# A change to a kernel

A Trainium2 kernel in Tile. Each change is traced through the code before it is run; then its result is given, and at the end why.

## The inputs

From the reference program:

~~~python
D_MODEL = 1024
BATCH = 1
SEQ = 2048
DEPTH = 1
GRID_W = 64
ATTN_HEADS = 8
HEAD_DIM = 64
ATTN_WIDTH = ATTN_HEADS * HEAD_DIM
WIN_ROWS = 8
WIN_COLS = 16
Q_COLS = 16
BAND_COLS = 2 * WIN_COLS
CONV_WIDTH = D_MODEL - ATTN_WIDTH
CONV_K = 31
IN_WIDTH = 3 * ATTN_WIDTH + 2 * CONV_WIDTH
N_EXPERTS = 16
EC_CAPACITY_FACTOR = 2
EXPERT_FF = 2048
NORM_EPS = 1e-6
kernel_name = "hybrid_natten_conformer_ec_moe_encoder"
_drawn_inputs = setup_inputs
def setup_inputs(seed: int = 0) -> dict:
    key = jax.random.key(seed)
    ks = jax.random.split(key, 20)
    f32 = jnp.float32
    nrm = lambda k, shape, scale: jax.random.normal(k, shape, f32) * scale
    gain = lambda k, shape: 1.0 + 0.02 * jax.random.normal(k, shape, f32)
    return {
        "x": jax.random.normal(ks[0], (BATCH, SEQ, D_MODEL), f32),
        "norm1_g": gain(ks[1], (DEPTH, D_MODEL)),
        "w_in": nrm(ks[2], (DEPTH, D_MODEL, IN_WIDTH), D_MODEL ** -0.5),
        "rpb": nrm(ks[3], (DEPTH, ATTN_HEADS, 2 * WIN_ROWS - 1, 2 * WIN_COLS - 1), 0.02),
        "conv_w": nrm(ks[4], (DEPTH, CONV_K, CONV_WIDTH), CONV_K ** -0.5),
        "conv_b": nrm(ks[5], (DEPTH, CONV_WIDTH), 0.02),
        "conv_ln_g": gain(ks[6], (DEPTH, CONV_WIDTH)),
        "conv_ln_b": nrm(ks[7], (DEPTH, CONV_WIDTH), 0.02),
        "attn_out_g": gain(ks[8], (DEPTH, ATTN_WIDTH)),
        "conv_out_g": gain(ks[9], (DEPTH, CONV_WIDTH)),
        "w_out": nrm(ks[10], (DEPTH, D_MODEL, D_MODEL), (2 * DEPTH * D_MODEL) ** -0.5),
        "norm2_g": gain(ks[11], (DEPTH, D_MODEL)),
        "w_router": nrm(ks[12], (DEPTH, D_MODEL, N_EXPERTS), D_MODEL ** -0.5),
        "w_gate": nrm(ks[13], (DEPTH, N_EXPERTS, D_MODEL, EXPERT_FF), D_MODEL ** -0.5),
        "w_up": nrm(ks[14], (DEPTH, N_EXPERTS, D_MODEL, EXPERT_FF), D_MODEL ** -0.5),
        "w_down": nrm(ks[15], (DEPTH, N_EXPERTS, EXPERT_FF, D_MODEL), (2 * DEPTH * EXPERT_FF) ** -0.5),
        "final_g": gain(ks[16], (D_MODEL,)),
    }
def setup_inputs(seed=0):
    import zlib
    import numpy as np
    out = dict(_drawn_inputs(seed))
    spreads = {}
    factors = {'norm1_g': 2.822,
     'rpb': 5.79,
     'conv_b': 3.305,
     'conv_ln_g': 4.918,
     'conv_ln_b': 5.644,
     'attn_out_g': 5.829,
     'conv_out_g': 5.747,
     'norm2_g': 5.831,
     'final_g': 2.859}
    for name, (base, spread) in spreads.items():
        noise = np.random.default_rng([zlib.crc32(name.encode()), seed]).standard_normal(out[name].shape)
        drawn = base * np.exp(spread * noise) if base else spread * noise
        out[name] = __import__('jax').numpy.asarray(drawn.astype(out[name].dtype))
    for name, factor in factors.items():
        out[name] = (out[name] * factor).astype(out[name].dtype)
    return out
~~~

## The kernel

This version passes the check below.

~~~python
from contextlib import ExitStack
import concourse.bass as bass
import concourse.tile as tile
from concourse import bass_utils, mybir
from concourse.masks import make_identity
from concourse._compat import with_exitstack
F32 = mybir.dt.float32
F32R = mybir.dt.float32r
BF16 = mybir.dt.bfloat16
I32 = mybir.dt.int32
AF = mybir.ActivationFunctionType
ALU = mybir.AluOpType
AX = mybir.AxisListType
P = 128
T = 2048
D = 1024
H = 8
E = 16
FF = 2048
CAP = 256
EPS = 1e-6
NEG = -1.0e30
BIG = 1024.0
EULER = 2.718281828459045
N_SLOTS = 22
PT_DVE = 2
POOL_LO = 1
LAG = 12
RG = [(0, 0, 12), (1, 4, 16), (1, 12, 16), (2, 20, 12)]
RV_ROWS = [12, 16, 12]
CB = [(0, 0, 24), (1, 8, 32), (1, 24, 32), (2, 40, 24)]
CV_COLS = [24, 32, 24]
TB_OFF = [0, 1920, 960]
TB_W = 3200
V_AT = [0, 16, 24, 8]
PV_G1, PV_CW, PV_CB, PV_OG = 0, 8, 132, 136
PV_N = 144
C_ONES, C_TRI, C_IOTA, C_BASE, C_AUX = 0, 128, 256, 512, 528
C_N = 528 + 32
@with_exitstack
def kernel_body(
    ctx: ExitStack,
    tc: tile.TileContext,
    x: bass.AP,
    xT: bass.AP,
    w_in: bass.AP,
    tb: bass.AP,
    pv: bass.AP,
    rows: bass.AP,
    w_router: bass.AP,
    w_out: bass.AP,
    w_gate: bass.AP,
    w_up: bass.AP,
    w_down: bass.AP,
    cst: bass.AP,
    out: bass.AP,
    dbg=None,
):
    nc = tc.nc
    dbg = dbg or {}
    ctx.enter_context(tc.manual_schedule())
    const = ctx.enter_context(tc.tile_pool(name="const", bufs=1))
    dram = ctx.enter_context(tc.tile_pool(name="dram", bufs=1, space=bass.MemoryType.DRAM))
    psum = ctx.enter_context(tc.tile_pool(name="psum", bufs=8, space=bass.MemoryType.PSUM))
    tiny = ctx.enter_context(tc.tile_pool(name="tiny", bufs=4))
    sm = ctx.enter_context(tc.tile_pool(name="sm", bufs=8))
    big = ctx.enter_context(tc.tile_pool(name="big", bufs=N_SLOTS))
    counter = [0]
    def uid(s):
        counter[0] += 1
        return f"{s}{counter[0]}"
    def slot(shape, dt=F32):
        return big.tile(shape, dt, tag="s", name=uid("s"))
    def e2(shape, dt=F32):
        return sm.tile(shape, dt, tag="e2", name=uid("e"))
    def col(n=1, dt=F32, tag="c"):
        return tiny.tile([P, n], dt, tag=f"{tag}{n}", name=uid("c"))
    def bank(shape, dt=F32):
        return psum.tile(shape, dt, tag="b", name=uid("b"))
    pe = [None]
    def mm(o, l, r, start, stop):
        pe[0] = nc.tensor.matmul(o, l, r, start=start, stop=stop)
    def tr(o, i, idt):
        pe[0] = nc.tensor.transpose(o, i, idt)
    def load(dst, src):
        i = nc.sync.dma_start(dst, src)
        tc.add_manual_dep(
            i.ins, pe[0].ins.name, mybir.DependencyInfo(mybir.DependencyClass.Sync, mybir.DependencyReason.DATA),
            reason="load order",
        )
    def mm3(o, lh, ll, rh, rl, start, stop):
        mm(o, lh, rh, start, False)
        mm(o, lh, rl, False, False)
        mm(o, ll, rh, False, stop)
    def split(hi, lo, src):
        nc.scalar.activation(hi, src, AF.Copy)
        nc.vector.tensor_tensor(lo, src, hi.bitcast(F32), op=ALU.subtract)
    ident = const.tile([P, P], F32, name="ident")
    make_identity(nc, ident)
    pv_sb = const.tile([P, PV_N], F32, tag="pv", name="pv_sb")
    nc.sync.dma_start(pv_sb, pv)
    ones = const.tile([P, 2], F32, name="ones")
    nc.vector.memset(ones, 1.0)
    nhalf = const.tile([P, 8], F32, name="nhalf")
    nc.gpsimd.memset(nhalf, -0.5)
    euler = const.tile([P, E], F32, name="euler")
    nc.gpsimd.memset(euler, EULER)
    def rsqrt_mean(ss, n, k=1):
        a = col(k)
        nc.vector.tensor_scalar(a, ss, 1.0 / n, EPS, op0=ALU.mult, op1=ALU.add)
        r = col(k)
        nc.gpsimd.tensor_tensor(out=r, in0=a, in1=nhalf[:, :k], op=ALU.pow)
        return r
    qh_scr = dram.tile([H * 64, T], F32R, name="qh_scr")
    ql_scr = dram.tile([H * 64, T], F32R, name="ql_scr")
    kh_scr = dram.tile([H * 64, T], F32R, name="kh_scr")
    kl_scr = dram.tile([H * 64, T], F32R, name="kl_scr")
    v_scr = dram.tile([H, 4, 64, 8, 64], F32, name="v_scr")
    dw_scr = dram.tile([4, P, 4, 512], F32, name="dw_scr")
    y_scr = dram.tile([4, P, 4, 512], F32, name="y_scr")
    acc = dram.tile([T, D], F32, name="acc")
    h2_scr = dram.tile([T, D], F32, name="h2_scr")
    hT = []
    def load_xT(c):
        ts_ = []
        for dh in range(2):
            t = slot([P, 4, 512])
            nc.sync.dma_start(
                t, xT[dh * 512 : (dh + 1) * 512, c * 512 : (c + 1) * 512].rearrange("(a p) t -> p a t", p=P)
            )
            ts_.append(t)
        return ts_
    def load_x(c):
        ts_ = []
        for hf in range(2):
            t = slot([P, 2, D])
            r0 = c * 512 + hf * 256
            nc.sync.dma_start(t, x[r0 : r0 + 256, :].rearrange("(a p) d -> p a d", p=P))
            ts_.append(t)
        return ts_
    def norm_scale(xs):
        ms = col(4, tag="ms")
        for j in range(4):
            t = xs[j // 2][:, j % 2, :]
            nc.scalar.activation(t, t, AF.Square, accum_out=ms[:, j : j + 1])
        return rsqrt_mean(ms, D, 4)
    def spread(r):
        rb = bank([P, 512])
        for j in range(4):
            tr(rb[:, j * P : (j + 1) * P], r[:, j : j + 1].to_broadcast([P, P]), ident)
        return rb
    def norm_apply(c, xt, rb):
        parts = [(slot([P, 4, 512], F32R), slot([P, 4, 512], F32R)) for _ in xt]
        def rest(k):
            dh, bs = k // 2, slice(2 * (k % 2), 2 * (k % 2) + 2)
            hi, lo = parts[dh]
            eng = nc.gpsimd if k == POOL_LO and c else nc.vector
            eng.tensor_tensor(out=lo[:, bs], in0=xt[dh][:, bs], in1=hi[:, bs].bitcast(F32), op=ALU.subtract)
        for k in range(4):
            dh, b = divmod(k, 2)
            v = xt[dh]
            for a in range(2 * b, 2 * b + 2):
                g = pv_sb[:, PV_G1 + dh * 4 + a : PV_G1 + dh * 4 + a + 1]
                nc.vector.scalar_tensor_tensor(v[:, a, :], v[:, a, :], g, rb, op0=ALU.mult, op1=ALU.mult)
            bs = slice(2 * b, 2 * b + 2)
            nc.scalar.activation(parts[dh][0][:, bs], v[:, bs], AF.Copy)
            if k:
                rest(k - 1)
        rest(3)
        hT.append(parts)
    def load_w(*cols):
        raw = const.tile([P, 8, 256], F32, tag="ab", name=uid("raw"))
        n = 256 // len(cols)
        for s, f0 in enumerate(cols):
            nc.sync.dma_start(
                raw[:, :, s * n : (s + 1) * n], w_in[:, f0 : f0 + n].rearrange("(d p) f -> p d f", p=P)
            )
        return raw
    def split_w(raw, s, eng=None):
        w = slot([P, 2, 8, P], F32R)
        v = raw[:, :, s * P : (s + 1) * P]
        nc.scalar.activation(w[:, 0], v, AF.Copy)
        (eng or nc.gpsimd).tensor_tensor(out=w[:, 1], in0=v, in1=w[:, 0].bitcast(F32), op=ALU.subtract)
        return w
    def proj(ps, w, c, permute=False):
        for d in range(8):
            rh, rl = hT[c][d // 4][0][:, d % 4, :], hT[c][d // 4][1][:, d % 4, :]
            if permute:
                rh = rh.rearrange("p (r b c) -> p b r c", r=8, b=4)
                rl = rl.rearrange("p (r b c) -> p b r c", r=8, b=4)
            mm3(ps, w[:, 0, d, :], w[:, 1, d, :], rh, rl, d == 0, d == 7)
    fill, later = [], []
    now, credit = [0], [0.0]
    def pump(t):
        now[0] += t
        credit[0] += t
        while fill and credit[0] >= fill[0][0]:
            cost, f = fill.pop(0)
            credit[0] -= cost
            f()
        if not fill:
            credit[0] = 0.0
        while later and later[0][0] <= now[0]:
            later.pop(0)[1]()
    def conv_block(i, u, parts):
        a = slot([P, T])
        tap_w = lambda k: pv_sb[:, PV_CW + i * 31 + k : PV_CW + i * 31 + k + 1]
        def first(s, e):
            nc.vector.tensor_scalar(
                a[:, s:e], u[:, s:e], tap_w(15), pv_sb[:, PV_CB + i : PV_CB + i + 1], op0=ALU.mult, op1=ALU.add
            )
        def tap(k, s, e):
            sh = k - 15
            s, e = max(s, -sh), min(e, T - max(0, sh))
            nc.vector.scalar_tensor_tensor(
                a[:, s:e], u[:, s + sh : e + sh], tap_w(k), a[:, s:e], op0=ALU.mult, op1=ALU.add
            )
        def to_tokens(b):
            ps = bank([P, 4, P])
            for j in range(4):
                tr(ps[:, j, :], a[:, (b * 4 + j) * P : (b * 4 + j + 1) * P], ident)
            st = e2([P, 4, P])
            nc.scalar.activation(st, ps, AF.Copy)
            nc.scalar.dma_start(dw_scr[b, :, :, i * P : (i + 1) * P], st)
        def finish():
            for b in range(4):
                later.append((now[0] + LAG + 4 * b, lambda b=b: to_tokens(b)))
        def steps(s, e):
            cost = 0.07 + (e - s) / 938
            q = [(cost / 2, lambda: first(s, e))]
            return q + [(cost, lambda k=k: tap(k, s, e)) for k in range(31) if k != 15]
        qs = [steps(s, e) for s, e in parts]
        qs[-1].append((0, finish))
        return qs
    def a_or_g(w, c):
        ps = bank([P, 512])
        proj(ps, w, c)
        return ps
    def gate_a(i, u, wa, wg, c, between=None):
        pg = a_or_g(wg, c)
        sg = e2([P, 512])
        nc.scalar.activation(sg, pg, AF.Sigmoid)
        if between:
            between()
        pa = a_or_g(wa, c)
        nc.vector.tensor_tensor(u[:, c * 512 : (c + 1) * 512], pa, sg, op=ALU.mult)
    def q_part(b, w, c):
        ps = bank([P, 512])
        proj(ps, w, c, permute=True)
        hi, lo = e2([P, 512], F32R), e2([P, 512], F32R)
        nc.scalar.activation(hi, ps, AF.Copy, scale=0.125)
        nc.vector.scalar_tensor_tensor(lo, ps, 0.125, hi.bitcast(F32), op0=ALU.mult, op1=ALU.subtract)
        cs = slice(c * 512, (c + 1) * 512)
        nc.sync.dma_start(qh_scr[b * P : (b + 1) * P, cs].bitcast(F32), hi.bitcast(F32))
        nc.sync.dma_start(ql_scr[b * P : (b + 1) * P, cs].bitcast(F32), lo.bitcast(F32))
    def k_part(b, w, c):
        ps = bank([P, 512])
        proj(ps, w, c)
        hi, lo = e2([P, 512], F32R), e2([P, 512], F32R)
        split(hi, lo, ps)
        cs = slice(c * 512, (c + 1) * 512)
        nc.sync.dma_start(kh_scr[b * P : (b + 1) * P, cs].bitcast(F32), hi.bitcast(F32))
        nc.sync.dma_start(kl_scr[b * P : (b + 1) * P, cs].bitcast(F32), lo.bitcast(F32))
    def v_part(hh, wh, wl, t):
        c, j = divmod(t, 4)
        ps = bank([P, 256])
        for d in range(8):
            lh = hT[c][d // 4][0][:, d % 4, j * P : (j + 1) * P]
            ll = hT[c][d // 4][1][:, d % 4, j * P : (j + 1) * P]
            mm3(ps, lh, ll, wh[:, d, :], wl[:, d, :], d == 0, d == 7)
        st = e2([P, 4, 64])
        nc.scalar.activation(st, ps.rearrange("p (h d) -> p h d", h=4), AF.Copy)
        r0 = 2 * (t % 2)
        nc.scalar.dma_start(
            v_scr[hh * 4 : (hh + 1) * 4, r0 : r0 + 2, :, t // 2, :].rearrange("h r c d -> (r c) h d"), st
        )
    heads = {}
    tbs = {}
    def load_qk(h):
        qt = slot([P, T], F32R)
        hs = slice(h * 64, (h + 1) * 64)
        for scr, o in ((qh_scr, (h % 2) * 64), (ql_scr, (1 - h % 2) * 64)):
            load(qt[o : o + 64].bitcast(F32), scr[hs].bitcast(F32))
        kh = slot([P, T], F32R)
        load(kh.bitcast(F32), kh_scr[hs].bitcast(F32).unsqueeze(0).to_broadcast([2, 64, T]))
        heads[h] = [qt, kh, None, None]
    def load_kl(h):
        if h % 2 == 0:
            kl = slot([P, T], F32R)
            load(kl.bitcast(F32), kl_scr[h * 64 : (h + 2) * 64, :].bitcast(F32))
        else:
            kl = heads[h - 1][2]
        heads[h][2] = kl
    def load_v(h):
        vt = slot([P, 32, 64])
        for cb, (_, c0, ncol) in enumerate(CB):
            load(vt[: 4 * ncol, V_AT[cb] : V_AT[cb] + 8, :], v_scr[h, :, c0 : c0 + ncol])
        heads[h][3] = vt
    def load_tb(h):
        for k, (o, w) in enumerate(((0, TB_OFF[1]), (TB_OFF[1], TB_W - TB_OFF[1]))):
            t = slot([P, w])
            load(t, tb[h, :, o : o + w])
            tbs[h, k] = t
    jobs = [("a", 1), ("q", 2), ("q", 3), ("a", 2), ("k", 0), ("k", 1), ("a", 3), ("k", 2), ("k", 3), ("v", 0), ("v", 1)]
    ws, raws = {}, {}
    def fetch(n):
        kind, i = jobs[n]
        if kind == "a":
            raws[n] = load_w(2048 + i * P, 1536 + i * P)
        elif kind == "v":
            raws[n] = load_w(1024 + i * 256)
        elif i % 2 == 0:
            raws[n] = raws[n + 1] = load_w(512 * (kind == "k") + i * P)
    def prepare(n):
        kind, i = jobs[n]
        raw = raws.pop(n)
        if kind == "v":
            wh, wl = slot([P, 8, 256], F32R), slot([P, 8, 256], F32R)
            nc.scalar.activation(wh, raw, AF.Copy)
            nc.gpsimd.tensor_tensor(out=wl, in0=raw, in1=wh.bitcast(F32), op=ALU.subtract)
            ws[n] = (wh, wl)
        elif kind == "a":
            ws[n] = [split_w(raw, 0), split_w(raw, 1)]
        else:
            ws[n] = [split_w(raw, i % 2)]
    xs, xts = {}, {}
    xs[0] = load_x(0)
    raw = load_w(2048, 1536)
    xts[0] = load_xT(0)
    xs[1], xts[1] = load_x(1), load_xT(1)
    r = norm_scale(xs[0])
    rb = spread(r)
    wg, wa = split_w(raw, 0, nc.vector), split_w(raw, 1, nc.vector)
    norm_apply(0, xts[0], rb)
    raw = load_w(0)
    xs[2], xts[2] = load_x(2), load_xT(2)
    wq = [split_w(raw, s) for s in range(2)]
    u = slot([P, T])
    conv = conv_block(0, u, [(0, 1024 - 15), (1024 - 15, T)])
    for c in range(4):
        if c < 3:
            r = norm_scale(xs[c + 1])
        gate_a(0, u, wa, wg, c)
        if c < 3:
            rb = spread(r)
            norm_apply(c + 1, xts[c + 1], rb)
            if c == 0:
                xs[3], xts[3] = load_x(3), load_xT(3)
        if c == 1 or c == 3:
            fill += conv.pop(0)
        if c == 2:
            fetch(0)
        if c == 3:
            prepare(0)
        for b in range(2):
            q_part(b, wq[b], c)
        pump((0, 0, 8, 16)[c])
    for n, (kind, i) in enumerate(jobs):
        if n + 1 < len(jobs):
            fetch(n + 1)
        w = ws.pop(n)
        if kind == "a":
            u = slot([P, T])
        for c in range(4):
            if c == 2 and n + 1 < len(jobs):
                prepare(n + 1)
            if kind == "a":
                gate_a(i, u, w[1], w[0], c)
                pump(9.4)
            elif kind == "v":
                if i == 1 and c == 3:
                    break
                for t in range(4):
                    v_part(i, *w, c * 4 + t)
                    pump(2.5)
                if i == 1:
                    if c == 0:
                        load_qk(0)
                        load_kl(0)
                    elif c == 1:
                        load_tb(0)
                        load_v(0)
            else:
                (q_part if kind == "q" else k_part)(i, w[0], c)
                pump(4.4)
        if kind == "a":
            fill += conv_block(i, u, [(0, T)])[0]
    attn = [slot([P, 4, 512]) for _ in range(4)]
    ys, ymv, wo = {}, {}, {}
    def conv_load(c):
        ys[c] = slot([P, 4, 512])
        ymv[c] = col(8, tag="mv")
        load(ys[c], dw_scr[c])
    def conv_stats(c, t):
        bst = col(6, tag="bs")
        nc.vector.bn_stats(bst, ys[c][:, t])
        nc.vector.bn_aggr(ymv[c][:, 2 * t : 2 * t + 2], bst)
    def conv_rstd(c):
        ymv[c, "r"] = rsqrt_mean(ymv[c].rearrange("p (r k) -> p r k", k=2)[:, :, 1], 1.0, 4)
    def conv_norm(c, t):
        y = ys[c][:, t]
        nc.vector.tensor_scalar(
            y, y, ymv[c][:, 2 * t : 2 * t + 1], ymv[c, "r"][:, t : t + 1], op0=ALU.subtract, op1=ALU.mult
        )
        nc.gpsimd.tensor_tensor(out=y, in0=y, in1=ln_gb[:, 0], op=ALU.mult)
        nc.gpsimd.tensor_tensor(out=y, in0=y, in1=ln_gb[:, 1], op=ALU.add)
    def conv_store(c):
        nc.gpsimd.dma_start(y_scr[c], ys[c])
    def wo_load(b):
        raw = slot([P, 2, D])
        load(raw, w_out[b * 256 : (b + 1) * 256, :].rearrange("(e p) f -> p e f", p=P))
        wo[b] = [None, None, raw]
    def wo_lead(b, s, k):
        if wo[b][0] is None:
            wo[b][0:2] = slot([P, 2, D], F32R), slot([P, 2, D], F32R)
        hi, lo, raw = (v[:, s, k * 512 : (k + 1) * 512] for v in wo[b])
        nc.scalar.activation(hi, raw, AF.Copy, scale=pv_sb[:, PV_OG + b * 2 + s : PV_OG + b * 2 + s + 1])
    def wo_rest(b, s, k):
        hi, lo, raw = (v[:, s, k * 512 : (k + 1) * 512] for v in wo[b])
        g = pv_sb[:, PV_OG + b * 2 + s : PV_OG + b * 2 + s + 1]
        nc.vector.scalar_tensor_tensor(lo, raw, g, hi.bitcast(F32), op0=ALU.mult, op1=ALU.subtract)
    tiles = [(h, rg, cb) for h in range(H) for rg in range(4) for cb in range(4)]
    st_p, st_pt, sums, outs = {}, {}, {}, {}
    asq, ara = {}, {}
    def scores(i):
        h, rg, cb = tiles[i]
        cv, c0, ncol = CB[cb]
        rv, r0, nr = RG[rg]
        if cb == 0:
            sums[h, rg] = (col(4, tag="nm"), col(4, tag="rs"))
        bt = tbs[h, cv % 2]
        boff = TB_OFF[cv] % TB_OFF[1] + sum(RV_ROWS[:rv]) * ncol
        n = nr * ncol
        qt, kh, kl, vt = heads[h]
        off = (h % 2) * 64
        qs = slice((rg * 4 + cb) * P, (rg * 4 + cb + 1) * P)
        ps = bank([P, 512])
        khv = kh.rearrange("p (r c) -> p r c", c=64)[:, r0 : r0 + nr, c0 : c0 + ncol]
        klv = kl.rearrange("p (r c) -> p r c", c=64)[off : off + 64, r0 : r0 + nr, c0 : c0 + ncol]
        mm(ps[:, :n], qt[:, qs], khv, True, False)
        mm(ps[:, :n], qt[off : off + 64, qs], klv, False, True)
        nm, rs_ = sums[h, rg]
        s = e2([P, 512])
        nc.vector.tensor_tensor_reduce(
            out=s[:, :n], in0=ps[:, :n], in1=bt[:, boff : boff + n], scale=-1.0, scalar=3.0e38,
            op0=ALU.add, op1=ALU.min, accum_out=nm[:, cb : cb + 1],
        )
        nc.scalar.activation(
            s[:, :n], s[:, :n], AF.Exp, bias=nm[:, cb : cb + 1], scale=-1.0, accum_out=rs_[:, cb : cb + 1]
        )
        st_p[i] = s
    def transposes(i):
        h, rg, cb = tiles[i]
        nk = 4 * CB[cb][2]
        nch = RG[rg][2] // 4
        s = st_p.pop(i)
        ps = bank([P, 512])
        for c in range(nch):
            tr(ps[:nk, c * P : (c + 1) * P], s[:, c * nk : (c + 1) * nk], ident)
        pt = e2([P, 512])
        if i % 5 < PT_DVE:
            nc.vector.tensor_copy(pt[:nk, : nch * P], ps[:nk, : nch * P])
        else:
            nc.scalar.activation(pt[:nk, : nch * P], ps[:nk, : nch * P], AF.Copy)
        st_pt[i] = pt
    def values(i):
        h, rg, cb = tiles[i]
        nk = 4 * CB[cb][2]
        rc0, nch = RG[rg][1] // 4, RG[rg][2] // 4
        pt = st_pt.pop(i)
        vt = heads[h][3]
        if cb == 0:
            outs[h, rg] = bank([P, 4, P])
        o = outs[h, rg]
        for c in range(nch):
            at = V_AT[cb] + rc0 + c
            w = 2 if at < 31 else 1
            mm(
                o[:, cb, 0 : w * 64], pt[:nk, c * P : (c + 1) * P], vt[:nk, at : at + w, :],
                c == 0, c == nch - 1,
            )
        if cb == 3:
            ri = col(4, tag="ri")
            nc.vector.reciprocal(ri, sums[h, rg][1])
            nc.vector.tensor_tensor(
                attn[rg][:, :, h * 64 : (h + 1) * 64], o[:, :, 0:64], ri[:, :].unsqueeze(2).to_broadcast([P, 4, 64]), op=ALU.mult
            )
    def attn_sumsq(rg, cb):
        if cb == 0:
            asq[rg] = col(4, tag="as")
        junk = e2([P, 512])
        nc.scalar.activation(junk, attn[rg][:, cb], AF.Square, accum_out=asq[rg][:, cb : cb + 1])
    def attn_rms(rg):
        ara[rg] = rsqrt_mean(asq[rg], 512, 4)
    def attn_scale(rg, cb):
        nc.vector.tensor_scalar(attn[rg][:, cb], attn[rg][:, cb], ara[rg][:, cb : cb + 1], None, op0=ALU.mult)
    gains = const.tile([P, 2 * D], F32, tag="ab", name="gains")
    nc.scalar.dma_start(gains, rows[0:2048].partition_broadcast(P))
    ln_gb, g2 = gains[:, 0:D].rearrange("p (a d) -> p a d", a=2), gains[:, D : 2 * D]
    wr = const.tile([P, 8, E], F32, name="wr")
    nc.scalar.dma_start(wr, w_router.rearrange("p (d e) -> p d e", d=8))
    aff = const.tile([P, 16, E], F32, name="aff")
    ma, mc, ym, yr, xm, hts, r2s, exs = {}, {}, {}, {}, {}, {}, {}, {}
    def stage_x(t):
        xm[t] = slot([P, 2, D])
        nc.sync.dma_start(xm[t][:, 0], x[t * P : (t + 1) * P, :])
    def stage_y(t):
        ym[t] = e2([P, 512])
        nc.sync.dma_start(ym[t], y_scr[t // 4, :, t % 4])
    def stage_z(t):
        nc.scalar.activation(ym[t], ym[t], AF.Silu)
        junk = e2([P, 512])
        ss = col(2, tag="ys")
        nc.scalar.activation(junk, ym[t], AF.Square, accum_out=ss[:, 0:1])
        yr[t] = rsqrt_mean(ss[:, 0:1], 512)
    def stage_w(t):
        nc.vector.tensor_scalar(ym[t], ym[t], yr.pop(t), None, op0=ALU.mult)
    def stage_a(rg, cb):
        if cb == 0:
            ma[rg] = (slot([P, 4, 512], F32R), slot([P, 4, 512], F32R))
        ps = bank([P, 4, P])
        for j in range(4):
            tr(ps[:, j, :], attn[rg][:, cb, j * P : (j + 1) * P], ident)
        hi, lo = (v.rearrange("p j (r k c) -> p j r k c", r=8, k=4)[:, :, :, cb] for v in ma[rg])
        split(hi, lo, ps.rearrange("p j (r c) -> p j r c", r=8))
    def stage_b(t):
        y = ym.pop(t)
        if t % 2 == 0:
            m = slot([P, 2, 2, 4, P], F32R)
            mc[t], mc[t + 1] = m[:, 0], m[:, 1]
        m = mc[t]
        ps = bank([P, 4, P])
        for j in range(4):
            tr(ps[:, j, :], y[:, j * P : (j + 1) * P], ident)
        split(m[:, 0], m[:, 1], ps)
    def stage_c(t, n):
        mh, ml = ma[t // 4]
        ts_, ns = slice((t % 4) * P, (t % 4 + 1) * P), slice(n * 512, (n + 1) * 512)
        ps = bank([P, 512])
        for e in range(8):
            wh, wl = wo[e // 2][0:2]
            lh, ll = (mh[:, e, ts_], ml[:, e, ts_]) if e < 4 else (mc[t][:, 0, e - 4], mc[t][:, 1, e - 4])
            mm3(ps, lh, ll, wh[:, e % 2, ns], wl[:, e % 2, ns], e == 0, e == 7)
        nc.vector.tensor_tensor(xm[t][:, 0, ns], ps, xm[t][:, 0, ns], op=ALU.add)
        if n:
            ss = col(2, tag="ss")
            nc.scalar.activation(xm[t][:, 1], xm[t][:, 0], AF.Square, accum_out=ss[:, 0:1])
            r2s[t] = rsqrt_mean(ss[:, 0:1], D)
    def stage_h(t):
        xt = xm[t]
        nc.sync.dma_start(acc[t * P : (t + 1) * P, :], xt[:, 0])
        nc.vector.scalar_tensor_tensor(xt[:, 1], xt[:, 0], r2s.pop(t), g2, op0=ALU.mult, op1=ALU.mult)
        nc.sync.dma_start(h2_scr[t * P : (t + 1) * P, :], xt[:, 1])
    def stage_d(t):
        xt = xm.pop(t)
        if t % 2 == 0:
            hts[t] = slot([P, 2, 8, P])
            hts[t + 1] = hts[t][:, 1]
            hts[t] = hts[t][:, 0]
        ht = hts[t]
        for b in range(2):
            ps = bank([P, 4, P])
            for j in range(4):
                tr(ps[:, j, :], xt[:, 1, (b * 4 + j) * P : (b * 4 + j + 1) * P], ident)
            if b == 0:
                nc.scalar.activation(ht[:, 0:4], ps, AF.Copy)
            else:
                nc.vector.tensor_copy(ht[:, 4:8], ps)
    def stage_r(t):
        ht = hts.pop(t)
        lg = bank([P, E])
        for d in range(8):
            mm(lg, ht[:, d], wr[:, d, :], d == 0, d == 7)
        mx = col()
        nc.vector.tensor_reduce(mx, lg, axis=AX.X, op=ALU.max)
        ex = col(E, tag="ex")
        nc.vector.tensor_scalar(ex, lg, mx, None, op0=ALU.subtract)
        nc.gpsimd.tensor_tensor(out=ex, in0=euler, in1=ex, op=ALU.pow)
        exs[t] = ex
    def stage_s(t):
        ex = exs.pop(t)
        sx = col()
        nc.vector.tensor_reduce(sx, ex, axis=AX.X, op=ALU.add)
        rx = col()
        nc.vector.reciprocal(rx, sx)
        nc.vector.tensor_scalar(aff[:, t, :], ex, rx, None, op0=ALU.mult)
    row0, rk, wins = [], [], {}
    def stage_k(t):
        if t == 0:
            row0.append(slot([P, 16, P]))
            rk.append(bank([P, 16]))
            mm(rk[0], ones16, zero16, True, False)
        a = aff[:, t, 0:1]
        ps = bank([P, P])
        tr(ps, a.to_broadcast([P, P]), ident)
        row = row0[0][:, t]
        nc.scalar.activation(row, ps, AF.Copy)
        w = []
        for k in range((t + 7) // 8):
            n = min(8, t - 8 * k)
            g = e2([P, 8, P], BF16)
            nc.vector.tensor_scalar(
                g[:, :n], row0[0][:, 8 * k : 8 * k + n], a, None, op0=ALU.is_lt, op1=ALU.add,
                accum_out=cnt[:, t, k : k + 1],
            )
            w += [g[:, j] for j in range(n)]
        eq, g = e2([P, P]), e2([P, P], BF16)
        nc.vector.scalar_tensor_tensor(eq, row, a, tri, op0=ALU.is_equal, op1=ALU.mult)
        nc.vector.scalar_tensor_tensor(g, row, a, eq, op0=ALU.is_lt, op1=ALU.add)
        wins[t] = w + [g]
    def stage_l(t):
        for j, g in enumerate(wins.pop(t)):
            mm(rk[0][:, j : j + 1], g, ones16[:, 0:1], False, j == t == 15)
    NT_ = len(tiles)
    LS, LT = 4, 2
    beside = {}
    def on(i, *fs):
        beside.setdefault(i, []).extend(fs)
    for c in range(4):
        o = 12 * c
        on(o, lambda c=c: conv_load(c))
        for t in range(4):
            on(o + 7 + t, lambda c=c, t=t: conv_stats(c, t))
            on(o + 12 + t, lambda c=c, t=t: conv_norm(c, t))
        on(o + 10, lambda c=c: conv_rstd(c))
        on(o + 16, lambda c=c: conv_store(c))
    for b in range(4):
        on((58, 66, 90, 106)[b], lambda b=b: wo_load(b))
        for n in range(4):
            i = (68, 76, 98, 114)[b] + (2 * n if b < 3 else n)
            on(i, lambda b=b, n=n: wo_lead(b, n // 2, n % 2))
            on(i + 1, lambda b=b, n=n: wo_rest(b, n // 2, n % 2))
    for cb in range(4):
        on(116 + cb, lambda cb=cb: attn_sumsq(0, cb))
        on(120 + cb, lambda cb=cb: attn_scale(0, cb))
        on(121 + cb, lambda cb=cb: attn_sumsq(1, cb))
        on(123 + cb, lambda cb=cb: stage_a(0, cb))
    on(127, lambda: attn_scale(1, 0))
    on(119, lambda: attn_rms(0))
    on(124, lambda: attn_rms(1))
    on(112, lambda: stage_y(0), lambda: stage_y(1))
    on(114, lambda: stage_x(0))
    on(116, lambda: stage_x(1))
    on(120, lambda: stage_y(2))
    on(124, lambda: stage_z(0))
    on(125, lambda: stage_z(1))
    on(126, lambda: stage_w(0))
    on(127, lambda: stage_w(1))
    for i in range(-LS, NT_):
        if i < 0:
            v_part(1, *w, 16 + i)
            pump(100)
        if i + LS < NT_:
            h, rg, cb = tiles[i + LS]
            k = rg * 4 + cb
            if h + 1 < H:
                if k == 1:
                    load_tb(h + 1)
                if k == 3:
                    load_qk(h + 1)
                if k == 5:
                    load_kl(h + 1)
                if k == 7:
                    load_v(h + 1)
            scores(i + LS)
        if 0 <= i + LT < NT_:
            transposes(i + LT)
        if i >= 0:
            values(i)
        for f in beside.pop(i, []):
            f()
    if "attn" in dbg:
        for rg in range(4):
            nc.sync.dma_start(dbg["attn"][rg], attn[rg])
        nc.sync.dma_start(dbg["dw"], dw_scr)
    if "stop2a" in dbg:
        return
    cs_t = e2([P, 512])
    nc.sync.dma_start(cs_t, cst[:, 0:512])
    small = const.tile([P, 2 * PV_N], BF16, tag="pv", name="small")
    nc.vector.tensor_copy(small[:, 0 : 2 * P], cs_t[:, C_ONES : C_ONES + 2 * P])
    ones16, tri = small[:, 0:P], small[:, P : 2 * P]
    levels = const.tile([P, 15], I32, name="levels")
    nc.vector.tensor_copy(levels, cs_t[:, C_IOTA + 1 : C_IOTA + 16])
    zero16 = small[:, 2 * P : 2 * P + 16]
    nc.vector.memset(zero16, 0.0)
    cnt = const.tile([P, 16, 2], F32, name="cnt")
    nc.vector.memset(cnt, 0.0)
    def gate_parts(ts_, e0, g):
        rest = e2([P, 16, g])[:, ts_]
        av = aff[:, ts_, e0 : e0 + g]
        gv = [aux[:, ts_, e0 : e0 + g, 2 + k] for k in range(3)]
        nc.vector.tensor_copy(gv[0], av)
        nc.vector.tensor_tensor(rest, av, gv[0], op=ALU.subtract)
        nc.vector.tensor_copy(gv[1], rest)
        nc.vector.tensor_tensor(gv[2], rest, gv[1], op=ALU.subtract)
    def route(e0, g, bits):
        thr = const.tile([P, g], I32, name=uid("thr"))
        state = {}
        steps = []
        def begin():
            nc.vector.memset(thr, 0)
        def offer(b, nb):
            k = (1 << nb) - 1
            lv = tiny.tile([P, k], I32, tag=f"lv{e0}", name=uid("lv"), bufs=1)
            nc.vector.tensor_scalar(lv, levels[:, :k], b, None, op0=ALU.logical_shift_left)
            cand = tiny.tile([P, k, g], I32, tag=f"cand{e0}", name=uid("cd"), bufs=1)
            nc.vector.tensor_tensor(
                cand, thr[:, :].unsqueeze(1).to_broadcast([P, k, g]), lv[:, :].unsqueeze(2).to_broadcast([P, k, g]),
                op=ALU.bitwise_or,
            )
            ge = e2([P, k, g, 16], BF16)
            nc.vector.tensor_tensor(
                ge, aff[:, :, e0 : e0 + g].rearrange("p t e -> p e t").unsqueeze(1).to_broadcast([P, k, g, 16]),
                cand.bitcast(F32).unsqueeze(3).to_broadcast([P, k, g, 16]), op=ALU.is_ge,
            )
            red = tiny.tile([P, k, g], BF16, tag=f"red{e0}", name=uid("rd"), bufs=2)
            with nc.allow_low_precision("counts up to 16"):
                nc.vector.tensor_reduce(red, ge, axis=AX.X, op=ALU.add)
            state["red"] = red
        def count(b, nb):
            tot = bank([P, (1 << nb) - 1, g])
            mm(tot, ones16, state["red"], True, True)
            state["tot"] = tot
        def take(b, nb):
            k = (1 << nb) - 1
            kf = tiny.tile([P, k, g], F32, tag=f"kf{e0}", name=uid("kf"), bufs=1)
            nc.vector.tensor_scalar(kf, state["tot"], CAP - 0.5, None, op0=ALU.is_ge)
            keep = tiny.tile([P, g], I32, tag=f"kp{e0}", name=uid("kp"), bufs=1)
            with nc.allow_low_precision("counts up to 15"):
                nc.vector.tensor_reduce(keep, kf.rearrange("p k g -> p g k"), axis=AX.X, op=ALU.add)
            nc.vector.scalar_tensor_tensor(thr, keep, b, thr, op0=ALU.logical_shift_left, op1=ALU.bitwise_or)
        b = 30
        prev = None
        while b:
            nb = min(bits, b)
            b -= nb
            def step(b=b, nb=nb, prev=prev):
                if prev is None:
                    begin()
                else:
                    take(*prev)
                offer(b, nb)
            steps.append((step, lambda b=b, nb=nb: count(b, nb)))
            prev = (b, nb)
        av = aff[:, :, e0 : e0 + g]
        def choose():
            take(*prev)
            sel = e2([P, 2, 17, g], BF16)
            state["sel"] = sel
            for k, op in ((0, ALU.is_gt), (1, ALU.is_equal)):
                nc.vector.tensor_tensor(
                    sel[:, k, 0:16], av, thr.bitcast(F32).unsqueeze(1).to_broadcast([P, 16, g]), op=op,
                )
            nc.vector.memset(sel[:, :, 16], 0.0)
        def before():
            sel = state["sel"]
            pre = bank([P, 2, 17, g])
            mm(pre, tri, sel, True, False)
            for t in range(16):
                mm(
                    pre[:, :, t + 1 : 17], ones16, sel[:, :, t].unsqueeze(2).to_broadcast([P, 2, 16 - t, g]),
                    False, t == 15,
                )
            state["pre"] = pre
        def place():
            sel, pre = state["sel"], state["pre"]
            ngt = tiny.tile([P, g], F32, tag=f"ngt{e0}", name=uid("ng"), bufs=1)
            nc.vector.tensor_copy(ngt, pre[:, 0, 16])
            pg, pe_, ke = e2([P, 16, g]), e2([P, 16, g]), e2([P, 16, g])
            nc.vector.scalar_tensor_tensor(pg, pre[:, 0, 0:16], -BIG, sel[:, 0, 0:16], op0=ALU.add, op1=ALU.mult)
            nc.vector.tensor_tensor(pe_, pre[:, 1, 0:16], ngt[:, :].unsqueeze(1).to_broadcast([P, 16, g]), op=ALU.add)
            nc.vector.scalar_tensor_tensor(ke, pe_, float(CAP), sel[:, 1, 0:16], op0=ALU.is_lt, op1=ALU.mult)
            nc.vector.scalar_tensor_tensor(pe_, pe_, -BIG, ke, op0=ALU.add, op1=ALU.mult)
            nc.vector.scalar_tensor_tensor(slots[:, :, e0 : e0 + g], pg, BIG, pe_, op0=ALU.add, op1=ALU.add)
            gate_parts(slice(0, 16), e0, g)
        return steps + [(choose, before), (place, lambda: None)]
    ids, gates, hot = {}, {}, {}
    def one_hot(e, ts_):
        if e not in hot:
            hot[e] = slot([P, 16, 256], BF16)
        for t in ts_:
            nc.vector.tensor_scalar(hot[e][:, t], iota, slots[:, t, e : e + 1], None, op0=ALU.is_equal)
    def make_list(e):
        oh = hot.pop(e)
        lp = bank([P, 2, 8])
        for hf in range(2):
            for t in range(16):
                mm(lp[:, hf, 0:5], oh[:, t, hf * P : (hf + 1) * P], aux[:, t, e, :], t == 0, t == 15)
        ls = col(12, tag="ls")
        l3 = ls.rearrange("p (h k) -> p h k", h=2)
        nc.vector.tensor_copy(l3[:, :, 0:5], lp[:, :, 0:5])
        idx = [col(1, I32, tag="idx") for _ in range(2)]
        for hf in range(2):
            nc.vector.scalar_tensor_tensor(
                idx[hf], l3[:, hf, 0:1], float(P), l3[:, hf, 1:2], op0=ALU.mult, op1=ALU.add
            )
        gt = col(2, tag="gt")
        nc.vector.tensor_tensor(gt, l3[:, :, 3], l3[:, :, 4], op=ALU.add)
        nc.vector.tensor_tensor(gt, gt, l3[:, :, 2], op=ALU.add)
        ids[e], gates[e] = idx, gt
    xs_raw, xsT = {}, {}
    def gather_rows(dst, src, idx):
        for hf in range(2):
            nc.gpsimd.indirect_dma_start(
                out=dst[:, hf, :], out_offset=None, in_=src,
                in_offset=bass.IndirectOffsetOnAxis(ap=idx[hf][:, :1], axis=0),
            )
    def gather(e):
        xs_raw[e] = slot([P, 2, D])
        gather_rows(xs_raw[e], h2_scr[:, :], ids[e])
    def turn(e, b, by_half=False):
        if b == 0:
            xsT[e] = (slot([P, 8, 256], F32R), slot([P, 8, 256], F32R))
        hi, lo = xsT[e]
        ps = bank([P, 2, 256])
        for hf in range(2):
            for j in range(2):
                d = b * 2 + j
                tr(ps[:, j, hf * P : (hf + 1) * P], xs_raw[e][:, hf, d * P : (d + 1) * P], ident)
        split(hi[:, b * 2 : b * 2 + 2], lo[:, b * 2 : b * 2 + 2], ps)
    raw_w, hl_w = {}, {}
    def load_part(u, part):
        e, k = divmod(u, 8)
        fs = slice(k * 256, (k + 1) * 256)
        if part < 2:
            raw = slot([P, 8, 256])
            load(raw, (w_gate, w_up)[part][e][:, fs].rearrange("(d p) f -> p d f", p=P))
        else:
            raw = slot([P, 2, D])
            load(raw, w_down[e][fs, :].rearrange("(c p) m -> p c m", p=P))
        raw_w[u, part] = raw
    def split_part(u, part, k):
        if k == 0:
            shape = [P, 8, 256] if part < 2 else [P, 2, D]
            hl_w[u, part] = (slot(shape, F32R), slot(shape, F32R))
        split(*(v.rearrange("p a b -> p (a b)")[:, k * 1024 : (k + 1) * 1024] for v in (*hl_w[u, part], raw_w[u, part])))
        if k == 1 and 0 < u < NU - 2:
            load_part(u + 2, part)
    hid = {}
    accs = {}
    def up_chunk(e, j):
        u = e * 8 + j // 2
        xh, xl = xsT[e]
        fs = slice((j % 2) * P, (j % 2 + 1) * P)
        ps = bank([P, 2, 256])
        for i in range(2):
            wh, wl = hl_w[u, i]
            for d in range(8):
                mm3(ps[:, i], wh[:, d, fs], wl[:, d, fs], xh[:, d], xl[:, d], d == 0, d == 7)
        return ps
    def act_chunk(e, j, ps):
        s = e2([P, 256])
        nc.scalar.activation(s, ps[:, 0], AF.Silu)
        nc.vector.tensor_tensor(s, s, ps[:, 1], op=ALU.mult)
        h = e2([P, 2, 256], F32R)
        split(h[:, 0], h[:, 1], s)
        hid[e, j] = h
    def down_chunk(e, j):
        if j == 0:
            accs[e] = [bank([P, 512]) for _ in range(4)]
        h = hid.pop((e, j))
        wh, wl = hl_w[e * 8 + j // 2, 2]
        for m in range(2):
            ms = slice(m * P, (m + 1) * P)
            for n in range(2):
                ns = slice(n * 512, (n + 1) * 512)
                mm3(
                    accs[e][m * 2 + n], h[:, 0, ms], h[:, 1, ms], wh[:, j % 2, ns], wl[:, j % 2, ns],
                    j == 0, j == 15,
                )
    def finish_expert(e):
        eo = slot([P, 2, D])
        for m in range(2):
            for n in range(2):
                dst = eo[:, m, n * 512 : (n + 1) * 512]
                g = gates[e][:, m : m + 1]
                if n == 0:
                    nc.scalar.activation(dst, accs[e][m * 2 + n], AF.Copy, scale=g)
                else:
                    nc.vector.tensor_scalar(dst, accs[e][m * 2 + n], g, None, op0=ALU.mult)
            nc.gpsimd.indirect_dma_start(
                out=acc[:, :], out_offset=bass.IndirectOffsetOnAxis(ap=ids[e][m][:, :1], axis=0),
                in_=eo[:, m, :], in_offset=None, compute_op=ALU.add,
            )
    NU = E * 8
    order = [(p_, k) for p_ in range(3) for k in range(2)]
    stage_b(0)
    for t in range(0, 16):
        if t + 2 < 16:
            stage_x(t + 2)
        if t + 3 < 16:
            stage_y(t + 3)
        if t + 1 < 16:
            stage_b(t + 1)
        rg, cb = t // 4 + 1, t % 4
        if rg < 4:
            stage_a(rg, cb)
        if rg + 1 < 4:
            attn_sumsq(rg + 1, cb)
            if cb == 3:
                attn_rms(rg + 1)
        if t >= 1:
            stage_h(t - 1)
        if t + 2 < 16:
            stage_z(t + 2)
        if t >= 2:
            stage_s(t - 2)
        stage_c(t, 0)
        if t + 2 < 16:
            stage_w(t + 2)
        if t < 11:
            attn_scale((t + 5) // 4, (t + 1) % 4)
        if t >= 1:
            stage_d(t - 1)
        if t >= 2:
            stage_k(t - 2)
        stage_c(t, 1)
        if t >= 1:
            stage_r(t - 1)
        if t >= 2:
            stage_l(t - 2)
        if t >= 11:
            load_part(*((0, 0), (0, 1), (0, 2), (1, 0), (1, 1))[t - 11])
    base = e2([P, 48])
    nc.sync.dma_start(base, cst[:, C_BASE : C_BASE + 48])
    load_part(1, 2)
    stage_h(15)
    tables = const.tile([P, 4 * D], BF16, tag="ab", name="tables")
    iota = tables[:, 0:256]
    aux = tables[:, 256 : 256 + 16 * E * 5].rearrange("p (t e k) -> p t e k", t=16, e=E)
    slots = tables[:, 256 + 16 * E * 5 : 256 + 16 * E * 7].bitcast(F32).rearrange("p (t e) -> p t e", e=E)
    stage_s(14)
    stage_d(15)
    nc.vector.tensor_copy(iota, cs_t[:, C_IOTA : C_IOTA + 256])
    nc.vector.tensor_copy(
        aux[:, :, :, 0:2], base[:, 16:48].rearrange("p (t k) -> p t k", k=2).unsqueeze(2).to_broadcast([P, 16, E, 2]),
    )
    stage_k(14)
    gate_parts(slice(0, 15), 0, 1)
    stage_r(15)
    stage_l(14)
    split_part(0, 0, 0)
    split_part(0, 0, 1)
    stage_s(15)
    stage_k(15)
    stage_l(15)
    c0 = col(16, tag="ct")
    nc.vector.tensor_tensor(c0, cnt[:, :, 0], cnt[:, :, 1], op=ALU.add)
    nc.vector.tensor_tensor(c0, base[:, 0:16], c0, op=ALU.subtract)
    nc.vector.tensor_tensor(slots[:, :, 0], c0, rk[0], op=ALU.add)
    one_hot(0, range(16))
    gate_parts(slice(15, 16), 0, 1)
    make_list(0)
    gather(0)
    for p_, k in order[2:]:
        split_part(0, p_, k)
    for b in range(4):
        turn(0, b)
    for part in range(3):
        load_part(2, part)
    todo, early = {}, {}
    def at(j, f, when=todo):
        when.setdefault(j, []).append(f)
    def steps_at(j, steps):
        for k, (f, g) in enumerate(steps):
            at(j + k, f)
            at(j + k + 1, g, early)
    steps_at(0, route(1, 1, 4))
    steps_at(10, route(2, E - 2, 2))
    fin = {}
    def final_load(t):
        y = slot([P, 2, D])
        nc.sync.dma_start(y[:, 0], acc[t * P : (t + 1) * P, :])
        fin[t] = y
    def final_norm(t):
        y = fin[t]
        ss = col(2, tag="ss")
        nc.scalar.activation(y[:, 1], y[:, 0], AF.Square, accum_out=ss[:, 0:1])
        fin[t, "r"] = rsqrt_mean(ss[:, 0:1], D)
    def final_store(t):
        y = fin.pop(t)
        nc.vector.scalar_tensor_tensor(y[:, 1], y[:, 0], fin.pop((t, "r")), last["fg"], op0=ALU.mult, op1=ALU.mult)
        nc.sync.dma_start(out[t * P : (t + 1) * P, :], y[:, 1])
    last = {}
    def last_begin():
        last["fg"] = slot([P, D])
        nc.sync.dma_start(last["fg"], rows[T : T + D].partition_broadcast(P))
        last["mine"] = slot([P, 2, D])
        gather_rows(last["mine"], acc[:, :], ids[E - 1])
    for e in range(1, E):
        j = (e - 1) * 16 + {1: 9, 2: 10}.get(e, 4)
        at(j, lambda e=e: one_hot(e, range(8)))
        at(j + 1, lambda e=e: one_hot(e, range(8, 16)))
        at(j + 2, lambda e=e: make_list(e))
        at(j + 2, lambda e=e: gather(e))
        for b in range(4):
            at(e * 16 - 2 + b // 2, lambda e=e, b=b: turn(e, b))
    at((E - 1) * 16 + 1, last_begin)
    for t in range(16):
        j = (E - 1) * 16 + 2 + t * 3 // 4
        at(j, lambda t=t: final_load(t))
        at(j + 1, lambda t=t: final_norm(t))
        at(j + 2, lambda t=t: final_store(t))
    for jj in range(E * 16 + 1):
        e, j = divmod(jj, 16)
        u = jj // 2
        ps = up_chunk(e, j) if e < E else None
        for f in early.pop(jj, []):
            f()
        if e < E:
            act_chunk(e, j, ps)
        if jj:
            down_chunk(*divmod(jj - 1, 16))
            if j == 0 and e < E:
                finish_expert(e - 1)
        if e == E:
            break
        for f in todo.pop(jj, []):
            f()
        if u + 1 < NU:
            for p_, k in order[(j % 2) * 3 : (j % 2) * 3 + 3]:
                split_part(u + 1, p_, k)
    e = E - 1
    mine, fg = last["mine"], last["fg"]
    res = slot([P, 2, D])
    for m in range(2):
        ss = col(2, tag="fs")
        for n in range(2):
            ns = slice(n * 512, (n + 1) * 512)
            nc.vector.scalar_tensor_tensor(
                mine[:, m, ns], accs[e][m * 2 + n], gates[e][:, m : m + 1], mine[:, m, ns], op0=ALU.mult, op1=ALU.add
            )
        nc.scalar.activation(res[:, m], mine[:, m], AF.Square, accum_out=ss[:, 0:1])
        r = rsqrt_mean(ss[:, 0:1], D)
        nc.vector.scalar_tensor_tensor(res[:, m], mine[:, m], r, fg, op0=ALU.mult, op1=ALU.mult)
        nc.gpsimd.indirect_dma_start(
            out=out, out_offset=bass.IndirectOffsetOnAxis(ap=ids[e][m][:, :1], axis=0),
            in_=res[:, m, :], in_offset=None,
        )
_ARGS = [
    "x", "xT", "w_in", "tb", "pv", "rows", "w_router", "w_out", "w_gate", "w_up", "w_down", "cst",
]
def _bias_index():
    import numpy as np
    none = 15 * 31
    out = np.full((P, TB_W), none, np.int64)
    qr, qc = np.divmod(np.arange(P), 16)
    for cv, ncol in enumerate(CV_COLS):
        cb, c0 = ((0, 0), (1, 8), (3, 40))[cv]
        off = TB_OFF[cv]
        for rv, nr in enumerate(RV_ROWS):
            rg, r0 = ((0, 0), (1, 4), (3, 20))[rv]
            q_r, q_c = (rg * 8 + qr)[:, None, None], (cb * 16 + qc)[:, None, None]
            k_r, k_c = (r0 + np.arange(nr))[None, :, None], (c0 + np.arange(ncol))[None, None, :]
            rs = np.clip(q_r - 4, 0, 24)
            cs = np.clip(q_c - 8, 0, 48)
            ok = (k_r >= rs) & (k_r < rs + 8) & (k_c >= cs) & (k_c < cs + 16)
            at = (k_r - q_r + 7) * 31 + (k_c - q_c + 15)
            out[:, off : off + nr * ncol] = np.where(ok, at, none).reshape(P, -1)
            off += nr * ncol
    return out
def _constants():
    import numpy as np
    p = np.arange(P)
    cst = np.zeros((P, C_N), np.float32)
    cst[:, C_ONES : C_ONES + P] = 1
    cst[:, C_TRI : C_TRI + P] = p[:, None] < p[None, :]
    cst[:, C_IOTA : C_IOTA + 256] = np.arange(256)
    cst[:, C_BASE : C_BASE + 16] = np.arange(16) * P
    for t in range(16):
        cst[:, C_AUX + 2 * t] = t
        cst[:, C_AUX + 2 * t + 1] = p
    return cst
def _layout(inputs):
    import numpy as np
    a = {k: np.asarray(v) for k, v in inputs.items()}
    x = a["x"][0]
    rpb = np.concatenate([a["rpb"][0].reshape(H, -1), np.full((H, 1), NEG, np.float32)], axis=1)
    by_part = lambda v: v.reshape(-1, P).T
    pv = np.concatenate(
        [
            by_part(a["norm1_g"][0]),
            a["conv_w"][0].reshape(31, 4, P).transpose(2, 1, 0).reshape(P, 124),
            by_part(a["conv_b"][0]),
            by_part(a["attn_out_g"][0]),
            by_part(a["conv_out_g"][0]),
        ],
        axis=1,
    )
    res = {
        "x": x,
        "xT": x.T,
        "w_in": a["w_in"][0],
        "tb": rpb[:, _bias_index()],
        "pv": pv,
        "rows": np.concatenate([a["conv_ln_g"][0], a["conv_ln_b"][0], a["norm2_g"][0], a["final_g"]]),
        "w_router": a["w_router"][0].reshape(8, P, E).transpose(1, 0, 2).reshape(P, 8 * E),
        "w_out": a["w_out"][0],
        "w_gate": a["w_gate"][0],
        "w_up": a["w_up"][0],
        "w_down": a["w_down"][0],
        "cst": _constants(),
    }
    return {k: np.ascontiguousarray(v) for k, v in res.items()}
def kernel(**inputs):
    import concourse.bacc as _bacc
    import concourse.tile as _tile
    from concourse import mybir as _mybir
    from concourse.bass_utils import run_bass_kernel_spmd as _run
    nc = _bacc.Bacc("TRN2", target_bir_lowering=False, num_devices=1)
    laid = _layout(inputs)
    arrays, args = {}, []
    for name in _ARGS:
        v = laid[name]
        arrays[f"in_{name}_dram"] = v
        args.append(nc.dram_tensor(f"in_{name}_dram", v.shape, _mybir.dt.from_np(v.dtype), kind="ExternalInput").ap())
    args.append(nc.dram_tensor("out_0_dram", (T, D), _mybir.dt.float32, kind="ExternalOutput").ap())
    with _tile.TileContext(nc) as tc:
        kernel_body(tc, *args)
    r = _run(nc, [arrays], core_ids=[0])
    return r.results[0]["out_0_dram"].reshape(1, T, D)
~~~

## The check

Each version is built for the chip and then run in the instruction-level simulator with its race detector on. The run must end, and the outputs must be finite and agree with the reference within bounds. A version can fail by a data race, a semaphore race, a deadlock, NaN or inf, wrong values, a read of memory that it has not written, or a refusal by the build. The simulator fills memory that was never written with NaN and refuses most reads of bytes that still belong to an earlier tile. Tile gives a tile its slot at its first write; tiles of one tag take their slots in the order in which the code first writes them, while other ready work may be reordered; a deadlock over slots is found when the kernel is built.

## Change 1, to the kernel above

~~~diff
--- before.py
+++ after.py
@@ -327,12 +327,12 @@
     xs[0] = load_x(0)
     raw = load_w(2048, 1536)
     xts[0] = load_xT(0)
-    xs[1], xts[1] = load_x(1), load_xT(1)
     r = norm_scale(xs[0])
     rb = spread(r)
     wg, wa = split_w(raw, 0, nc.vector), split_w(raw, 1, nc.vector)
+    raw = load_w(0)
+    xs[1], xts[1] = load_x(1), load_xT(1)
     norm_apply(0, xts[0], rb)
-    raw = load_w(0)
     xs[2], xts[2] = load_x(2), load_xT(2)
     wq = [split_w(raw, s) for s in range(2)]
     u = slot([P, T])
@@ -354,7 +354,7 @@
             prepare(0)
         for b in range(2):
             q_part(b, wq[b], c)
-        pump((0, 0, 8, 16)[c])
+        pump((0, 4, 14, 24)[c])
     for n, (kind, i) in enumerate(jobs):
         if n + 1 < len(jobs):
             fetch(n + 1)
~~~

### Trace

1. The diff, hunk by hunk.
 - Hunk 1, in the preamble: `xs[1], xts[1] = load_x(1), load_xT(1)` moves below the two `split_w` calls. `raw = load_w(0)` moves above it and above `norm_apply(0, ...)`. Touched: sync DMA order, tag "ab" (`const`, one buffer) and tag "s" (`big`, `N_SLOTS = 22`).
 - Hunk 2: `pump((0, 0, 8, 16)[c])` becomes `pump((0, 4, 14, 24)[c])`. Touched: when conv block 0's steps are emitted, hence the first write of its accumulator `a` (tag "s") and reads of `u`.

2. Hunk 1, tag "ab". Does `load_w(0)` overwrite weights still needed? `wg, wa = split_w(raw, 0, nc.vector), split_w(raw, 1, nc.vector)` stands before the reassignment, so the name `raw` is right. The new DMA waits for those ACT and DVE reads, which need only the first `load_w`, already queued. `wq = [split_w(raw, s) ...]` still follows the new load, and nothing else takes "ab" between. Closed.

3. Hunk 1, queue order. `load_x(1)` now sits on the sync queue behind a DMA that waits for `wg`/`wa`. Those splits stand behind `norm_scale(xs[0])` on ACT, and neither needs chunk 1. `xs[1]` is first read at c = 0 by `norm_scale(xs[c + 1])`, after its load. There is no cycle here.

4. Hunk 2, the values read. Block 0's first part is `(0, 1009)`. A step costs 0.07 + 1009/938 = 1.146, and `first` costs 0.573. At c = 0 `fill` is empty and credit is zeroed. At c = 1 `fill += conv.pop(0)` precedes `pump(4)`: `first` and two taps run, leaving 1.136, under 1.146. The largest shift, k = 30, reads `u` up to 1009 + 15 = 1024, and `gate_a` has written columns 0 to 1023 by then. So the data are present.

5. Slots, first trips. Does the earlier first write of `a` fit? At c = 0, before `norm_apply(1)`, live: parts of chunk 0 (4), xT1 (2), x2 (2), xT2 (2), `wg`, `wa`, `wq` (4), `u` (1) = 15; x1 is spent after `norm_scale`. The call adds 4 parts and frees xT1: 17. Loading x3 and xT3 gives 21.

6. At c = 1, `norm_scale(xs[2])` ends x2: 19. In `norm_apply(2)`, hi0, lo0 and hi1 make 22; xT2's first half ends with `rest(1)`, lo1 takes its place, and xT2's second half ends with `rest(3)`: 21. The 21 are 12 parts, x3 (2), xT3 (2), weights (4), `u`. Then `pump(4)` runs `first`, and `a` becomes the 22nd. It still fits.

7. At c = 2, `norm_scale(xs[3])` frees x3: 20, namely 12 parts, xT3 (2), weights (4), `u`, `a`. `norm_apply(3)`: hi0 makes 21, lo0 makes 22. hi1, written by the k = 2 activation, needs a 23rd. Can one come free? xT3's first half is last read by `rest(1)`, on gpsimd since c is 3 there. That instruction needs only hi0, lo0 and the scaled input, so as ready work it may go ahead of hi1. Then hi1 obtains that slot: 22 again.

8. Next, lo1 of the second half is first written by `rest(2)`. Live: 12 older parts, hi0, lo0, hi1, xT3's second half, four weights, `u`, `a` = 22. Who can release one?
 - xT3's second half is read by `rest(2)` and `rest(3)`, the very instructions that write lo1.
 - `wg` and `wa` are last read in `gate_a` at c = 3, `wq` in `q_part` at c = 3; both read `hT[3]`, so they need lo1.
 - `u` and `a` stay until conv's second part and `to_tokens`, which need `u`'s last 512 columns from `gate_a` at c = 3.
 - Chunk parts 0 to 2 are read again by the q, k and v jobs afterwards.
Every holder waits, directly or through `hT[3]`, for lo1.

9. The count against the earlier constants: with `pump(0)` at c = 1, `a` is absent and `norm_apply(3)` starts from 19, peaking at 22 for hi1 and again for lo1. The pool has exactly the room for that order, and `a` at c = 1 is one more.

10. The rest of hunk 2: 14 and 24 only bring later taps forward; at c = 3 the second part is queued after `gate_a` has written all of `u`. No further fault.

11. Weighing: hunk 1 is clean. Hunk 2 gives `a` a slot before chunk 3's parts; same-tag first writes keep code order, so no reordering lets lo1 go first. The slot wait is circular on every schedule, and the forecast is a deadlock found at build.

Verdict before the run: it deadlocks (chance of passing: 4 in 100).

### Result

The version deadlocked.

~~~text
DeadlockException: Deadlock detected!
Tile s77_552 (needed by I-567, InstTensorTensor from kernel.py::158) is waiting for a slot of tag 's' of pool 'big' (bufs=22); all of that tag's slots are held by s10_121, s11_124, s17_137, s18_138, s19_139, s20_140, s25_165, s26_168, s27_171, s28_172, s36_240, s37_241, s38_242, s39_243, s43_266, s57_397, s58_398, s59_399, s60_400, s74_549, s75_550, s76_551.
If the tiles on a line above must be live at the same time, raise bufs= for their tag or give some of them another tag.
  line 1119, in kernel: with _tile.TileContext(nc) as tc:
~~~

## Trying a fix

Step 8 found it: `s77_552` is lo1 of `norm_apply(3)`, I-567 its subtraction in `rest`, and the 22 names are its 22 holders, `a` among them through the `pump` at c = 1. A repair must delay that first write until chunk 3's parts own slots.

~~~diff
--- before.py
+++ after.py
@@ -355,5 +355,5 @@
         for b in range(2):
             q_part(b, wq[b], c)
-        pump((0, 4, 14, 24)[c])
+        pump((0, 0, 14, 24)[c])
     for n, (kind, i) in enumerate(jobs):
         if n + 1 < len(jobs):
~~~

With no credit at c = 1, `a` is written after `norm_apply(3)`; lo1 is then slot 22, and `a` takes the room xT3 leaves. The risk is the larger later credits: block 0 now finishes in job `("a", 1)` at c = 3, near 75.6. Counting on, the peaks at later `prepare` calls stay at 22, and each old accumulator reaches `to_tokens` before the next pair of weights. Taps read only written columns of `u`. A pass is likely. Chance of passing: 92 in 100.

The patched version passed the check.

The run confirms that 22 buffers serve the moved loads and the values 14 and 24; it was not run on a chip. The patch cures the fault and gives up the conv taps at c = 1. "A repair must delay" is too strong: one slot more for the tag, or another tag for one of the holders, as the message proposes, would also let lo1 in if SBUF has the room; neither was run. "each old accumulator reaches `to_tokens`" first is false: block 3's is still live when job `("v", 0)` prepares the next pair.

## Why change 1 failed

The rule is in the given account of Tile: a tile gets its slot at its first write, and first writes of one tag keep the order of the code. In the passing kernel `pump(0)` at c = 1 kept `a` unwritten until after `norm_apply(3, ...)`, whose own peak was already the whole pool. The moved loads play no part: they stand in the patched version too.

On a chip. The build stops while the instructions are being ordered, so no program exists and nothing reaches a chip.

The trace in hindsight. Steps 7 and 8 decided it, and both hold. So do the recounts: step 4's credit of 1.136 under 1.146, step 5's 21, step 6's 22, step 9's start from 19 with peak 22. The failing result settles step 7's open point, whether `rest(1)` could go ahead of hi1: `s76` holds a slot and `s42` is gone. Step 10's 14 and 24 ran in the patched version, though without the 4 credited at c = 1.

To carry over. When a change makes a lazily started piece of work begin earlier, recount the live tiles of its pool tag at every later first write, and ask whether any holder can be released without that write.
